# A change to a kernel

A Trainium2 kernel in Tile. Each change is traced through the code before it is run; then its result is given, and at the end why.

## The inputs

From the reference program:

~~~python
D_MODEL = 1024
BATCH = 1
SEQ = 512
DEPTH = 1
CONV_CH = D_MODEL // 2
CONV_WIDTH = 31
N_HEADS = 8
HEAD_DIM = 64
ATTN_WIDTH = N_HEADS * HEAD_DIM
D_FF = ((8 * D_MODEL // 3 + 255) // 256) * 256
Q_BLOCK = 128
EPS = 1e-6
COL_SIZES = (2 * CONV_CH,
             ATTN_WIDTH,
             ATTN_WIDTH,
             ATTN_WIDTH,
             N_HEADS,
             D_MODEL,
             D_MODEL)
IN_COLS = sum(COL_SIZES)
COL_SPLITS = tuple(int(s) for s in np.cumsum(COL_SIZES)[:-1])
kernel_name = "hybrid_conformer_conv_fox_attention_swiglu"
_drawn_inputs = setup_inputs
def setup_inputs(seed: int = 0) -> dict:
    key = jax.random.key(seed)
    ks = jax.random.split(key, 20)
    f32 = jnp.float32
    def nrm(k, shape, fan_in):
        return jax.random.normal(k, shape, f32) * fan_in ** -0.5
    def gain(k, shape):
        return 1.0 + 0.02 * jax.random.normal(k, shape, f32)
    return {
        "x": jax.random.normal(ks[0], (BATCH, SEQ, D_MODEL), f32),
        "g_mix": gain(ks[1], (DEPTH, D_MODEL)),
        "w_in": nrm(ks[2], (DEPTH, D_MODEL, IN_COLS), D_MODEL),
        "b_forget": jax.random.uniform(ks[3], (DEPTH, N_HEADS), f32, 2.0, 5.0),
        "w_dw": nrm(ks[4], (DEPTH, CONV_WIDTH, CONV_CH), CONV_WIDTH),
        "b_dw": 0.02 * jax.random.normal(ks[5], (DEPTH, CONV_CH), f32),
        "g_conv_ln": gain(ks[6], (DEPTH, CONV_CH)),
        "b_conv_ln": 0.02 * jax.random.normal(ks[7], (DEPTH, CONV_CH), f32),
        "w_conv_out": nrm(ks[8], (DEPTH, CONV_CH, D_MODEL), CONV_CH),
        "g_q": gain(ks[9], (DEPTH, HEAD_DIM)),
        "g_k": gain(ks[10], (DEPTH, HEAD_DIM)),
        "w_attn_out": nrm(ks[11], (DEPTH, ATTN_WIDTH, D_MODEL), ATTN_WIDTH),
        "w_out": nrm(ks[12], (DEPTH, D_MODEL, D_MODEL), D_MODEL),
        "g_ffn": gain(ks[13], (DEPTH, D_MODEL)),
        "w_ffn_in": nrm(ks[14], (DEPTH, D_MODEL, 2 * D_FF), D_MODEL),
        "w_ffn_out": nrm(ks[15], (DEPTH, D_FF, D_MODEL), D_FF),
    }
def setup_inputs(seed=0):
    import zlib
    import numpy as np
    out = dict(_drawn_inputs(seed))
    spreads = {}
    factors = {'g_mix': 5.522,
     'b_dw': 10.492,
     'g_conv_ln': 20.209,
     'b_conv_ln': 48.698,
     'g_q': 8.0,
     'g_k': 8.0,
     'g_ffn': 10.351}
    for name, (base, spread) in spreads.items():
        noise = np.random.default_rng([zlib.crc32(name.encode()), seed]).standard_normal(out[name].shape)
        drawn = base * np.exp(spread * noise) if base else spread * noise
        out[name] = __import__('jax').numpy.asarray(drawn.astype(out[name].dtype))
    for name, factor in factors.items():
        out[name] = (out[name] * factor).astype(out[name].dtype)
    return out
~~~

## The kernel

This version passes the check below.

~~~python
from contextlib import ExitStack, contextmanager
import concourse.bass as bass
import concourse.tile as tile
from concourse import mybir
from concourse._compat import with_exitstack
from concourse.masks import make_causal_mask, make_identity, make_upper_triangular
F32 = mybir.dt.float32
F32R = mybir.dt.float32r
BF16 = mybir.dt.bfloat16
AF = mybir.ActivationFunctionType
ALU = mybir.AluOpType
AX = mybir.AxisListType
P = 128
S = 512
NT = S // P
D = 1024
KT = D // P
CC = 512
NJ = CC // P
CW = 31
H = 8
HD = 64
AW = H * HD
DFF = 2816
NF = DFF // P
EPS = 1e-6
NEG = -1e30
A1, A2, Q0, K0, V0, GA0, GB0 = 0, 512, 1024, 1536, 2048, 2568, 3592
@with_exitstack
def hybrid_layer(ctx, tc, x, g_mix, w_in, b_forget, w_dw, b_dw, g_ln, b_ln, w_conv_out,
                 g_q, g_k, w_attn_out, w_out, g_ffn, w_ffn_in, w_ffn_out, out):
    nc = tc.nc
    A, G = nc.scalar, nc.gpsimd
    x, out = x[0], out[0]
    w_in, w_conv_out, w_attn_out = w_in[0], w_conv_out[0], w_attn_out[0]
    w_out, w_ffn_in, w_ffn_out = w_out[0], w_ffn_in[0], w_ffn_out[0]
    keep = ctx.enter_context(tc.tile_pool(name="keep", bufs=1))
    wp = ctx.enter_context(tc.tile_pool(name="wp", bufs=2))
    big = ctx.enter_context(tc.tile_pool(name="big", bufs=1))
    sm = ctx.enter_context(tc.tile_pool(name="sm", bufs=4))
    ps = ctx.enter_context(tc.tile_pool(name="ps", bufs=4, space=bass.MemoryType.PSUM))
    side = tc.alloc_tile_pool(name="side", bufs=1, side="right", reuse_waits="tile")
    ctx.enter_context(tc.manual_schedule())
    def acc(n=512):
        return ps.tile([P, n], F32, tag="acc", name="acc")
    def mx(n=512):
        return ps.tile([P, n], F32, tag="mx", name="mx")
    def slot(dt=F32, name="s2"):
        return big.tile([P, 542], dt, tag="s2", bufs=26, name=name)
    def g8(dt=F32, name="g8"):
        return side.tile([P, 4, 512], dt, tag="g8", bufs=5, name=name)
    def x4(dt=F32, name="x4"):
        return big.tile([P, D], dt, tag="x4", bufs=4, name=name)
    def wk(dt=F32, name="wk"):
        return big.tile([P, 512], dt, tag="wk", bufs=4, name=name)
    def split(hi, lo, src):
        A.copy(hi, src)
        V.tensor_tensor(lo, src, hi.bitcast(F32), op=ALU.subtract)
    class Line:
        now = 0
        threads = []
        pe = ve = 0.0
        margin = 1000
        filler = None
        @classmethod
        def pe_adds(cls, ns):
            cls.pe += ns
            while cls.filler and cls.ve <= cls.pe - cls.margin:
                ve = cls.ve
                if next(cls.filler, True):
                    cls.filler = None
                cls.ve += min(ve - cls.pe, 0)
        @classmethod
        def ve_adds(cls, ns):
            cls.ve = max(cls.ve, cls.pe) + ns
        @classmethod
        def spawn(cls, gen, delay=0, order=0):
            th = [cls.now + delay, gen, order]
            cls.threads.append(th)
            return th
        @classmethod
        def step(cls, th):
            try:
                th[0] = cls.now + next(th[1])
            except StopIteration:
                cls.threads.remove(th)
        @classmethod
        def tick(cls):
            cls.now += 1
            for th in sorted(cls.threads, key=lambda th: th[2]):
                while th in cls.threads and th[0] <= cls.now:
                    cls.step(th)
        @classmethod
        def join(cls, *ths):
            for th in ths:
                while th in cls.threads:
                    cls.pe = max(cls.pe, cls.ve)
                    cls.step(th)
    class Clocked:
        def __init__(self, engine, adds):
            self.engine, self.adds = engine, adds
        def __getattr__(self, name):
            f = getattr(self.engine, name)
            def call(out, *args, **kw):
                n = 1
                for d in out.shape[1:]:
                    n *= d
                self.adds(name, n, args)
                return f(out, *args, **kw)
            return call
    def v_adds(name, n, args):
        if name in ("tensor_reduce", "bn_stats"):
            n = 512
        Line.ve_adds((66 + n * (8 if name == "reciprocal" else 1)) / 0.96 + 20)
    def t_adds(name, n, args):
        if name == "transpose":
            Line.pe_adds(56 if args[0].dtype == F32R else 107)
        else:
            Line.pe_adds(max(n / 2.4, 107) if args[0].dtype == F32R else n / 0.6)
    V, T = Clocked(nc.vector, v_adds), Clocked(nc.tensor, t_adds)
    plan = []
    def add_group(w, kt, nk, c0, n, pair=None):
        first = len(plan)
        for k0 in range(0, kt, nk):
            plan.append(dict(w=w, k0=k0, nk=nk, c0=c0, n=n, pair=pair))
        return range(first, len(plan))
    ga1 = [add_group(w_in, KT, 4, A1 + j * P, P, A2 + j * P) for j in range(2)]
    ga2 = add_group(w_in, KT, 2, A1 + 256, 256, A2 + 256)
    gq = add_group(w_in, KT, 2, Q0, 512)
    gk = add_group(w_in, KT, 2, K0, 512)
    gv = [add_group(w_in, KT, 4, V0 + 256, 256 + H), add_group(w_in, KT, 4, V0, 256)]
    order_g = ((1, 0), (1, 1), (0, 0), (0, 1))
    gg = [add_group(w_in, KT, 2, (GA0, GB0)[wh] + g * 512, 512) for wh, g in order_g]
    gya = [add_group(w_attn_out, 4, 2, g * 512, 512) for g in range(2)]
    gyc = [add_group(w_conv_out, 4, 2, g * 512, 512) for g in range(2)]
    go = [add_group(w_out, KT, 2, c * 512, 512) for c in range(2)]
    RAW = 3
    by_dma = [*range(gq[0], gg[0][0]), *range(gg[1][0], gg[-1][-1] + 1)]
    loaded, ready = [], []
    def halves(d):
        return [(0, d["c0"])] + ([(d["n"], d["pair"])] if d["pair"] is not None else [])
    def w_rows(d, c0):
        rows = d["w"][d["k0"] * P:(d["k0"] + d["nk"]) * P, :].rearrange("(k p) c -> p k c", p=P)
        return rows[:, :, c0:c0 + d["n"]]
    def load(i):
        while len(loaded) <= min(i, len(plan) - 1):
            d = plan[len(loaded)]
            n = d["n"]
            cols = n * (1 if d["pair"] is None else 2)
            raw = wp.tile([P, d["nk"], cols], F32, tag="raw", bufs=RAW, name="wraw")
            for at, c0 in halves(d):
                nc.sync.dma_start(raw[:, :, at:at + n], w_rows(d, c0))
            loaded.append(raw)
    def prepare(i):
        while len(ready) <= min(i, len(plan) - 1):
            load(len(ready))
            raw = loaded[len(ready)]
            loaded[len(ready)] = None
            hi = wp.tile(list(raw.shape), F32R, tag="whi", bufs=3, name="whi")
            lo = wp.tile(list(raw.shape), F32R, tag="wlo", bufs=3, name="wlo")
            A.copy(hi, raw)
            if len(ready) in by_dma:
                d = plan[len(ready)]
                A.activation(lo, raw, AF.Copy, scale=-1.0)
                for at, c0 in halves(d):
                    G.dma_start(lo[:, :, at:at + d["n"]], w_rows(d, c0), accum_op=ALU.add)
            else:
                V.tensor_tensor(lo, raw, hi.bitcast(F32), op=ALU.subtract)
            ready.append((hi, lo))
    def chunk(i):
        prepare(i + 2)
        load(i + 2 + RAW)
        d = plan[i]
        return ready[i][0], ready[i][1], d["k0"], d["nk"]
    def mm3(o, l_hi, l_lo, r_hi, r_lo, first, last):
        T.matmul(o, l_hi, r_hi, start=first, stop=False)
        T.matmul(o, l_hi, r_lo, start=False, stop=False)
        T.matmul(o, l_lo, r_hi, start=False, stop=last)
    def t_block(o, ch, col, r_of, k_end, passes=(0, 1, 2), by_k=True):
        hi, lo, k0, nk = ch
        if by_k and passes == (0, 1, 2):
            order = [(kk, p) for kk in range(nk) for p in passes]
        else:
            order = [(kk, p) for p in passes for kk in range(nk)]
        for kk, p in order:
            T.matmul(o, (hi, hi, lo)[p][:, kk, col:col + P], r_of(k0 + kk)[p == 1],
                     start=k0 + kk == 0 and p == 0, stop=k0 + kk == k_end and p == 2)
    def t_group(group, cols, r_of, done, before=None):
        bank = [acc() for _ in cols]
        k_end = plan[group[-1]]["k0"] + plan[group[-1]]["nk"] - 1
        for i in group:
            ch = chunk(i)
            if before:
                before(i)
            for s, col in enumerate(cols):
                t_block(bank[s], ch, col, r_of, k_end)
                if i == group[-1]:
                    done(s, bank)
                Line.tick()
    def n_group(group, l_of, done, tail=1, accs=acc):
        n = plan[group[0]]["n"]
        bank = [accs(n) for _ in range(NT)]
        k_end = plan[group[-1]]["k0"] + plan[group[-1]]["nk"] - 1
        def one(ch, t):
            hi, lo, k0, nk = ch
            for kk in range(nk):
                l_hi, l_lo = l_of(k0 + kk, t)
                mm3(bank[t], l_hi, l_lo, hi[:, kk, :], lo[:, kk, :], k0 + kk == 0, k0 + kk == k_end)
        body, last = group[:len(group) - tail], group[len(group) - tail:]
        for i in body:
            ch = chunk(i)
            for t in range(NT):
                one(ch, t)
                Line.tick()
        prepare(last[0] + 2)
        load(last[0] + 2 + RAW)
        chs = [ready[i] + (plan[i]["k0"], plan[i]["nk"]) for i in last]
        todo = [(t, ch) for t in range(NT) for ch in chs]
        for t, ch in todo:
            one(ch, t)
            if t == NT - 1 and (tail == 1 or ch is not chs[-1]):
                prepare(last[0] + 3 + [c is ch for c in chs].index(True))
            if ch is chs[-1]:
                done(t, bank[t])
            Line.tick()
    def gain_row(g, queue):
        rows = [slot(name="grow")[0:1, :512] for _ in range(2)]
        for c, r_ in enumerate(rows):
            queue.dma_start(r_, g[:, c * 512:(c + 1) * 512])
        return rows
    def gain_bcast(row, bank):
        res = []
        for c in range(2):
            b_ = bank()
            T.matmul(b_, onesr.bitcast(F32)[0:1, :], row[c], start=True, stop=True)
            res.append(b_)
        return res
    xt = [x4(name=f"x{t}") for t in range(NT)]
    def load_x(t, queues):
        for c, queue in zip((0, 512), queues):
            queue.dma_start(xt[t][:, c:c + 512], x[t * P:(t + 1) * P, c:c + 512])
    load_x(0, (nc.sync, A))
    load_x(1, (nc.sync, A))
    row = gain_row(g_mix, nc.sync)
    onesr = keep.tile([P, P], F32R, name="onesr")
    V.memset(onesr.bitcast(F32), 1.0)
    ident = keep.tile([P, P], F32, name="ident")
    make_identity(nc, ident)
    nhalf = keep.tile([P, 32], F32, name="nhalf")
    V.memset(nhalf, -0.5)
    load(1)
    load_x(2, (nc.sync, nc.sync))
    load_x(3, (nc.sync, nc.sync))
    load(2)
    g_ps = gain_bcast(row, acc)
    hT_hi = side.tile([P, KT, S], F32R, name="hT_hi")
    hT_lo = side.tile([P, KT, S], F32R, name="hT_lo")
    def rstd(ss, scale, n=1):
        ms = sm.tile([P, n], F32, tag=f"ms{n}", bufs=4 if n == 1 else 2, name="ms")
        V.tensor_scalar(ms, ss, scale, EPS, op0=ALU.mult, op1=ALU.add)
        return power(ms, n)
    def power(ms, n=1):
        r = sm.tile([P, n], F32, tag=f"rs{n}", bufs=4 if n == 1 else 2, name="rs")
        G.tensor_tensor(r, ms, nhalf[:, :n], op=ALU.pow)
        return r
    def half(tl, c):
        return tl[:, c * 512:c * 512 + 512]
    def mean_sq(dst, tl, c):
        junk = wk(BF16, name="junk")
        A.activation(junk, half(tl, c), AF.Square, scale=D ** -0.5, accum_out=dst[:, c:c + 1])
    def rstd2(ms2):
        ms = sm.tile([P, 1], F32, tag="ms1", name="ms")
        V.scalar_tensor_tensor(ms, ms2[:, 0:1], EPS, ms2[:, 1:2], op0=ALU.add, op1=ALU.add)
        return power(ms)
    def x_stats(t, on_both=False):
        ms2 = sm.tile([P, 2], F32, tag="ms2", name="ms2")
        mean_sq(ms2, xt[t], 0)
        if on_both:
            xh = half(xt[t], 1)
            V.tensor_tensor_reduce(wk(name="junk_v"), xh, xh, 1.0 / D, 0.0, op0=ALU.mult, op1=ALU.add,
                                   accum_out=ms2[:, 1:2])
        else:
            mean_sq(ms2, xt[t], 1)
        return rstd2(ms2)
    def transpose4(src):
        pt = mx()
        for k in range(4):
            T.transpose(pt[:, k * P:(k + 1) * P], src[:, k * P:(k + 1) * P], ident)
        return pt
    def to_hT(t, c, pt, hi, lo):
        split(hi[:, c * 4:c * 4 + 4, t * P:(t + 1) * P], lo[:, c * 4:c * 4 + 4, t * P:(t + 1) * P],
              pt.rearrange("p (k c) -> p k c", c=P))
    def x_scale(t, c, inv):
        V.scalar_tensor_tensor(half(xt[t], c), half(xt[t], c), inv, g_ps[c], op0=ALU.mult, op1=ALU.mult)
    def x_rest(t):
        for c in range(2):
            x_scale(t, c, inv[t])
        yield 3
        for c in range(2):
            to_hT(t, c, transpose4(half(xt[t], c)), hT_hi, hT_lo)
    apad = [None] * NJ
    def conv_in(j, p1, p2, c0=0, n=S):
        sg = wk(name="sg")
        A.activation(sg[:, :n], p2, AF.Sigmoid)
        V.tensor_tensor(apad[j][:, 30 + c0:30 + c0 + n], p1, sg[:, :n], op=ALU.mult)
    for j in range(NJ):
        apad[j] = slot(name=f"apad{j}")
        G.memset(apad[j][:, :30], 0.0)
    def first_pairs(groups, r_hi, r_lo, late, done, early=None):
        (a0, a1), (b0, b1) = groups
        def ahead(i):
            prepare(i)
            load(i + RAW)
        ahead(a0)
        banks = {}
        for i, hf in ((a0, 0), (a1, 0), (b0, 0), (a0, 1), (a1, 1), (b0, 1), (b1, 0), (b1, 1)):
            if i in (a0, b0):
                banks[i, hf] = [(mx if (i, hf) == (b0, 1) else acc)(256) for _ in range(2)]
            bank = banks[i - plan[i]["k0"] // 4, hf]
            cs = slice(hf * 256, hf * 256 + 256)
            r_of = lambda k: (r_hi[:, k, cs], r_lo[:, k, cs])
            if (i, hf) == (a0, 1):
                late()
            passes = (0, 1, 2)
            ahead(i)
            ch = ready[i] + (plan[i]["k0"], plan[i]["nk"])
            if (i, hf) == (a0, 0):
                passes = (1, 2)
                for s in range(2):
                    t_block(bank[s], ch, s * P, r_of, KT - 1, (0,))
                if early:
                    early()
            if (i, hf) == (a1, 0):
                ahead(b0)
            for s in range(2):
                t_block(bank[s], ch, s * P, r_of, KT - 1, passes, by_k=hf == 1)
                if s and hf and i < b1:
                    ahead(b1 + (a0, a1, b0).index(i))
                if s and i in (a1, b1):
                    done(i == b1, bank, hf * 256, 256)
                Line.tick()
    inv = [x_stats(0, True), None, None, None]
    x_scale(0, 0, inv[0])
    pt0 = [transpose4(half(xt[0], 0))]
    inv[1] = x_stats(1, True)
    x_scale(1, 0, inv[1])
    x_scale(0, 1, inv[0])
    pt0.append(transpose4(half(xt[0], 1)))
    x_scale(1, 1, inv[1])
    to_hT(0, 0, pt0[0], hT_hi, hT_lo)
    pt1 = transpose4(half(xt[1], 0))
    prepare(0)
    to_hT(1, 0, pt1, hT_hi, hT_lo)
    to_hT(0, 1, pt0[1], hT_hi, hT_lo)
    def x_second():
        pt = transpose4(half(xt[1], 1))
        prepare(1)
        ms2 = sm.tile([P, 2], F32, tag="ms2", name="ms2")
        mean_sq(ms2, xt[2], 0)
        to_hT(1, 1, pt, hT_hi, hT_lo)
        mean_sq(ms2, xt[2], 1)
        inv[2] = rstd2(ms2)
        inv[3] = x_stats(3)
    x_th = [Line.spawn(x_rest(t), t - 2) for t in (2, 3)]
    first_pairs(ga1[:2], hT_hi, hT_lo, lambda: Line.join(*x_th),
                lambda j, bank, c0, n: conv_in(j, bank[0], bank[1], c0, n), x_second)
    identr = side.tile([P, P], F32R, name="identr")
    A.copy(identr, ident)
    prm_n = big.tile([34, CC], F32, tag="wk", bufs=4, name="prm_n")
    G.dma_start(prm_n[:CW, :], w_dw[0])
    G.dma_start(prm_n[CW:CW + 1, :], b_dw)
    G.dma_start(prm_n[CW + 1:CW + 2, :], g_ln)
    G.dma_start(prm_n[CW + 2:CW + 3, :], b_ln)
    gqk = side.tile([P, 2, HD], F32, name="gqk")
    G.dma_start(gqk[:, 0, :], g_q.broadcast_to([P, HD]))
    G.dma_start(gqk[:, 1, :], g_k.broadcast_to([P, HD]))
    bf = side.tile([P, H], F32, name="bf")
    G.dma_start(bf, b_forget.broadcast_to([P, H]))
    tri = big.tile([P, P], F32, tag="wk", bufs=4, name="tri")
    make_upper_triangular(nc, tri, 1.0, diag=True)
    mask = side.tile([P, S], F32, name="mask")
    G.memset(mask, 0.0)
    make_causal_mask(nc, mask[:, 384:512], NEG)
    trir = side.tile([P, P], F32R, name="trir")
    prm = side.tile([P, NJ, 34], F32, name="prm")
    h_r = lambda k: (hT_hi[:, k, :], hT_lo[:, k, :])
    h_l = lambda k, t: (hT_hi[:, k, t * P:(t + 1) * P], hT_lo[:, k, t * P:(t + 1) * P])
    pp = mx()
    for j in range(NJ):
        T.transpose(pp[:, j * 34:(j + 1) * 34], prm_n[:, j * P:(j + 1) * P], ident[:34, :34])
    V.tensor_copy(prm.rearrange("p j c -> p (j c)"), pp[:, :NJ * 34])
    A.copy(trir, tri)
    V.tensor_tensor(gqk[:, 0, :], gqk[:, 0, :], gqk[:, 1, :], op=ALU.mult)
    V.tensor_scalar(gqk[:, 0, :], gqk[:, 0, :], HD ** -0.5, None, op0=ALU.mult)
    cv = [slot(name=f"cv{j}") for j in range(NJ)]
    def conv():
        for js in ((0, 1), (2, 3)):
            for tap in range(CW):
                for j in js:
                    yield False
                    if tap == 0:
                        V.tensor_scalar(cv[j][:, :S], apad[j][:, 0:S], prm[:, j, 0:1], prm[:, j, CW:CW + 1],
                                        op0=ALU.mult, op1=ALU.add)
                    else:
                        V.scalar_tensor_tensor(cv[j][:, :S], apad[j][:, tap:tap + S], prm[:, j, tap:tap + 1],
                                               cv[j][:, :S], op0=ALU.mult, op1=ALU.add)
    Line.filler = conv()
    def conv_done(s, bank):
        if s % 2:
            conv_in(2 + s // 2, bank[s - 1], bank[s])
    t_group(ga2, [0, 256, 128, 384], h_r, conv_done)
    def qk_done(dst):
        def done(t, b):
            A.copy(dst[:, t, :], b)
        return done
    def qk_norm(dst, gain):
        ssh = sm.tile([P, NT * H], F32, tag="ssh", bufs=2, name="ssh")
        for t in range(NT):
            sq = wk(name="sq")
            A.activation(sq, dst[:, t, :], AF.Square)
            yield 1
            V.tensor_reduce(ssh[:, t * H:(t + 1) * H], sq.rearrange("p (h d) -> p h d", d=HD), axis=AX.X, op=ALU.add)
        inv = rstd(ssh, 1.0 / HD, NT * H)
        yield 8
        for t in range(NT):
            d3 = dst[:, t, :].rearrange("p (h d) -> p h d", d=HD)
            V.tensor_tensor(d3, d3, inv[:, t * H:(t + 1) * H].unsqueeze(2).to_broadcast([P, H, HD]), op=ALU.mult)
            if gain is not None:
                yield 1
                G.tensor_tensor(d3, d3, gain.unsqueeze(1).to_broadcast([P, H, HD]), op=ALU.mult)
            yield 1
    qn, kn = g8(name="qn"), g8(name="kn")
    n_group(gq, h_l, qk_done(qn))
    qn_th = Line.spawn(qk_norm(qn, gqk[:, 0, :]))
    n_group(gk, h_l, qk_done(kn))
    kn_th = Line.spawn(qk_norm(kn, None))
    vv = [[slot(F32R, "vv") for _ in range(2)] for _ in range(NT)]
    v4 = lambda t, g: vv[t][g][:, :512].rearrange("p (q b s d) -> p q b s d", b=2, s=2, d=HD)
    fz = side.tile([P, NT, H], F32, name="fz")
    def v_done(g):
        def done(t, b):
            raw = wk(name="v")
            n = 256 + H * g
            A.copy(raw[:, :n], b[:, :n])
            if g == 1:
                V.tensor_tensor(fz[:, t, :], raw[:, 256:256 + H], bf, op=ALU.add)
            src = raw[:, :256].rearrange("p (q b d) -> p q b d", b=2, d=HD)
            for odd in range(2):
                A.copy(v4(t, g)[:, :, odd, odd, :], src[:, :, odd, :])
            for odd in range(2):
                G.tensor_tensor(v4(t, g)[:, :, odd, 1 - odd, :], src[:, :, odd, :],
                                v4(t, g)[:, :, odd, odd, :].bitcast(F32), op=ALU.subtract)
        return done
    c_q = side.tile([P, NT, H, 2], F32R, name="c_q")
    c_k = side.tile([P, NT, H, 2], F32R, name="c_k")
    def forget():
        scr, scr_r = wk(name="scr"), wk(F32R, name="scr_r")
        part = lambda tl, i: tl[:, i * NT * H:(i + 1) * NT * H].rearrange("p (t h) -> p t h", h=H)
        az, e, t1, t2, sr, lf, pre, c_n = (part(scr, i) for i in range(8))
        V.tensor_scalar(az, fz, -1.0, None, op0=ALU.mult)
        V.tensor_tensor(az, az, fz, op=ALU.max)
        A.activation(e, az, AF.Exp, scale=-1.0)
        yield 2
        V.tensor_scalar(az, fz, 0.0, None, op0=ALU.min)
        V.tensor_scalar(t1, e, 2.0, None, op0=ALU.add)
        V.reciprocal(t1, t1)
        V.tensor_tensor(t1, t1, e, op=ALU.mult)
        V.tensor_tensor(t2, t1, t1, op=ALU.mult)
        V.tensor_scalar(sr, t2, 1.0 / 15, None, op0=ALU.mult)
        for n in (13, 11, 9, 7, 5, 3):
            V.scalar_tensor_tensor(sr, sr, 1.0 / n, t2, op0=ALU.add, op1=ALU.mult)
        V.scalar_tensor_tensor(sr, sr, 1.0, t1, op0=ALU.add, op1=ALU.mult)
        V.scalar_tensor_tensor(lf, sr, -2.0, az, op0=ALU.mult, op1=ALU.add)
        V.memset(pre[:, 0, :], 0.0)
        for t in range(1, NT):
            V.tensor_tensor(pre[:, t, :], pre[:, t - 1, :], lf[:, t - 1, :], op=ALU.add)
        lf_hi, lf_lo, pr_hi, pr_lo = (part(scr_r, i) for i in range(4))
        split(lf_hi, lf_lo, lf)
        split(pr_hi, pr_lo, pre)
        yield 7
        co = mx()[:, :NT * H]
        fl2 = lambda a_: a_.rearrange("p t h -> p (t h)")
        T.matmul(co, trir, fl2(lf_hi), start=True, stop=False)
        T.matmul(co, trir, fl2(lf_lo), start=False, stop=False)
        T.matmul(co, onesr, fl2(pr_hi), start=False, stop=False)
        T.matmul(co, onesr, fl2(pr_lo), start=False, stop=True)
        V.tensor_copy(c_n, co.rearrange("p (t h) -> p t h", h=H))
        split(c_q[:, :, :, 0], c_q[:, :, :, 1], c_n)
        V.tensor_scalar(c_k, c_q.bitcast(F32), -1.0, None, op0=ALU.mult)
    n_group(gv[0], h_l, v_done(1))
    fg_th = Line.spawn(forget())
    n_group(gv[1], h_l, v_done(0))
    sq_t, sk_t = [], []
    for i in range(2):
        a_ = side.tile([P, NT, 196], F32R, name=f"sq{i}")
        b_ = side.tile([P, NT, 132], F32R, name=f"sk{i}")
        G.memset(a_.bitcast(F32)[:, :, 194:196], 1.0)
        G.memset(b_.bitcast(F32)[:, :, 128:130], 1.0)
        sq_t.append(a_)
        sk_t.append(b_)
    OT = [None] * 4
    def h_split(h):
        hs = slice(h * HD, (h + 1) * HD)
        sq, sk = sq_t[h % 2], sk_t[h % 2]
        A.copy(sk[:, :, 64:128], kn[:, :, hs])
        A.copy(sq[:, :, 0:64], qn[:, :, hs])
        A.copy(sq[:, :, 64:128], sq[:, :, 0:64].bitcast(F32))
        G.tensor_tensor(sk[:, :, 0:64], kn[:, :, hs], sk[:, :, 64:128].bitcast(F32), op=ALU.subtract)
        G.tensor_tensor(sq[:, :, 128:192], qn[:, :, hs], sq[:, :, 0:64].bitcast(F32), op=ALU.subtract)
    def h_aug(h):
        G.tensor_copy(sq_t[h % 2][:, :, 192:194], c_q[:, :, h, :].bitcast(F32))
        G.tensor_copy(sk_t[h % 2][:, :, 130:132], c_k[:, :, h, :].bitcast(F32))
    def h_tr(src, c0, n, copy):
        pt = mx()
        for t in range(NT):
            T.transpose(pt[:n, t * P:(t + 1) * P].bitcast(F32R), src[:, t, c0:c0 + n], identr)
        o = slot(F32R, "qkt")
        copy(o[:n, :S], pt[:n, :])
        return o
    where = {0: (0, 0), 1: (1, 0), 2: (2, 0), 3: (2, 256)}
    def h_scores(ops):
        k1, q1, k2, q2 = ops
        banks = {3: mx(), 2: mx(), 1: mx()}
        banks[0] = banks[2]
        sp = {}
        for i in (3, 2, 0, 1):
            n = (i + 1) * P
            o = 384 if i == 0 else 0
            qs = slice(i * P, n)
            sp[i] = banks[i][:, o:o + n]
            T.matmul(sp[i], q1[:, qs], k1[:, :n], start=True, stop=False)
            T.matmul(sp[i], q2[:68, qs], k2[:68, :n], start=False, stop=True)
        probs = {}
        nms = {}
        rs_ = {}
        for i in (3, 2, 1, 0):
            n = (i + 1) * P
            pr = wk(name="p")
            nm = sm.tile([P, 1], F32, tag="nm", name="nm")
            V.tensor_tensor_reduce(pr[:, :n], sp[i], mask[:, 512 - n:], -1.0, 3.0e38,
                                   op0=ALU.add, op1=ALU.min, accum_out=nm)
            rsum = sm.tile([P, 1], F32, tag="rsum", name="rsum")
            A.activation(pr[:, :n], pr[:, :n], AF.Exp, bias=nm, scale=-1.0, accum_out=rsum)
            probs[i] = pr
            rs_[i] = rsum
        for i in (3, 2, 1, 0):
            n = (i + 1) * P
            rinv = sm.tile([P, 1], F32, tag="rinv", name="rinv")
            V.reciprocal(rinv, rs_[i])
            V.tensor_scalar(probs[i][:, :n], probs[i][:, :n], rinv, None, op0=ALU.mult)
        return probs
    def h_probsT(probs):
        banks = {}
        for b_, kbs in ((2, (2, 3)), (1, (1,)), (0, (0,))):
            pt = mx()
            for kb in kbs:
                o = where[kb][1]
                for i in range(kb, NT):
                    T.transpose(pt[:, o + (i - kb) * P:o + (i - kb + 1) * P], probs[i][:, kb * P:(kb + 1) * P], ident)
            n = (512, 384, 384)[b_]
            hi, lo = slot(F32R, "pth")[:, :n], slot(F32R, "ptl")[:, :n]
            split(hi, lo, pt[:, :n])
            banks[b_] = (hi, lo)
        return banks
    def h_out(h, banks):
        pv = mx()
        todo = [(kb, 0) for kb in range(NT)] + [(kb, 1) for kb in reversed(range(NT))]
        for kb, w in todo:
            b_, o = where[kb]
            part_ = banks[b_][w]
            n = S - kb * P
            first, last = (kb, w) == todo[0], (kb, w) == todo[-1]
            lv = vv[kb][h // 4][:, (h % 4) * P:(h % 4 + 1) * P]
            T.matmul(pv[:, kb * P:], lv, part_[:, o:o + n], start=first, stop=last)
        if h % 2 == 0:
            OT[h // 2] = big.tile([P, 2, S], F32R, tag="x4", bufs=4, name="OT")
        rs = slice((h % 2) * HD, (h % 2 + 1) * HD)
        rl = slice((1 - h % 2) * HD, (2 - h % 2) * HD)
        o_ = wk(name="o")
        A.copy(o_[rs, :], pv[rl, :])
        V.tensor_tensor(o_[rs, :], pv[rs, :], o_[rs, :], op=ALU.add)
        A.copy(OT[h // 2][rs, 0, :], o_[rs, :])
        G.tensor_tensor(OT[h // 2][rs, 1, :], o_[rs, :], OT[h // 2][rs, 0, :].bitcast(F32), op=ALU.subtract)
    def h_operands(h):
        sq, sk = sq_t[h % 2], sk_t[h % 2]
        k1 = h_tr(sk, 0, 128, A.copy)
        q1 = h_tr(sq, 0, 128, V.tensor_copy)
        yield 1
        k2 = h_tr(sk, 64, 68, A.copy)
        q2 = h_tr(sq, 128, 68, A.copy)
        if h + 1 < H:
            h_split(h + 1)
            h_aug(h + 1)
        return k1, q1, k2, q2
    def attention():
        while any(th in Line.threads for th in (qn_th, kn_th, fg_th)):
            yield 1
        h_split(0)
        h_aug(0)
        yield 5
        ops = yield from h_operands(0)
        yield 2
        probs = h_scores(ops)
        for h in range(H):
            yield 2
            if h + 1 < H:
                ops = yield from h_operands(h + 1)
                yield 2
            else:
                yield 1
            banks = h_probsT(probs)
            yield 2 if h else 3
            h_out(h, banks)
            if h + 1 < H:
                probs = h_scores(ops)
    att_th = Line.spawn(attention())
    gate = {}
    for (wh, g), grp in zip(order_g, gg):
        gt = g8(name="gate")
        gate[wh, g] = gt
        t_group(grp, [0, 128, 256, 384], h_r, lambda s, bank: A.copy(gt[:, s, :], bank[s]))
    aT = []
    def gate_sigmoid(wh):
        for g in range(2):
            for s in range(4):
                A.activation(gate[wh, g][:, s, :], gate[wh, g][:, s, :], AF.Sigmoid)
                yield s % 2
    def conv_norm():
        lnt = []
        def normalise(t):
            pt, mv, r = lnt[t]
            ln = slot(name="ln")[:, :S]
            V.tensor_scalar(ln, pt, mv[:, 0:1], r, op0=ALU.subtract, op1=ALU.mult)
            lnt[t] = ln
        for t in range(NT):
            pt = mx()
            for j in range(NJ):
                T.transpose(pt[:, j * P:(j + 1) * P], cv[j][:, t * P:(t + 1) * P], ident)
            st = sm.tile([P, 6], F32, tag="bst", name="bst")
            V.bn_stats(st, pt)
            mv = sm.tile([P, 2], F32, tag="mv", name="mv")
            V.bn_aggr(mv, st)
            lnt.append((pt, mv, rstd(mv[:, 1:2], 1.0)))
            if t:
                normalise(t - 1)
            yield 1
        normalise(NT - 1)
        yield 3
        for j in range(NJ):
            pt = mx()
            for t in range(NT):
                T.transpose(pt[:, t * P:(t + 1) * P], lnt[t][:, j * P:(j + 1) * P], ident)
            A.activation(cv[j][:, :S], pt, AF.Silu, bias=prm[:, j, CW + 2:CW + 3], scale=prm[:, j, CW + 1:CW + 2])
            hi, lo = slot(F32R, "aThi"), slot(F32R, "aTlo")
            split(hi[:, :S], lo[:, :S], cv[j][:, :S])
            aT.append((hi, lo))
            yield 1
    while Line.filler and not next(Line.filler, True):
        pass
    Line.filler = None
    sig_th = Line.spawn(gate_sigmoid(1))
    def ya_done(g):
        def done(s, bank):
            V.tensor_tensor(gate[1, g][:, s, :], bank[s], gate[1, g][:, s, :], op=ALU.mult)
        return done
    merged, m_ths = [], []
    def m_split(g, s, hi, lo):
        A.copy(hi[:, :S], gate[0, g][:, s, :])
        yield 1 + g
        V.tensor_tensor(lo[:, :S], gate[0, g][:, s, :], hi[:, :S].bitcast(F32), op=ALU.subtract)
    def yc_done(g):
        def done(s, bank):
            V.tensor_tensor(gate[0, g][:, s, :], bank[s], gate[0, g][:, s, :], op=ALU.mult)
            (V if g else G).tensor_tensor(gate[0, g][:, s, :], gate[0, g][:, s, :], gate[1, g][:, s, :], op=ALU.add)
            hi, lo = slot(F32R, "mhi"), slot(F32R, "mlo")
            merged.append((hi, lo))
            m_ths.append(Line.spawn(m_split(g, s, hi, lo), 1 - g))
        return done
    ot_r = lambda k: (OT[k][:, 0, :], OT[k][:, 1, :])
    at_r = lambda k: (aT[k][0][:, :S], aT[k][1][:, :S])
    cols4 = [0, 128, 256, 384]
    ln_th = Line.spawn(conv_norm())
    for g in range(2):
        t_group(gya[g], cols4, ot_r, ya_done(g), before=lambda i: Line.join(att_th) if i == gya[0][1] else None)
    Line.join(sig_th, ln_th)
    row = gain_row(g_ffn, G)
    Line.spawn(gate_sigmoid(0))
    for g in range(2):
        t_group(gyc[g], cols4, at_r, yc_done(g))
    x1 = []
    for t in range(NT):
        xx = x4(name=f"x1_{t}")
        G.dma_start(xx, x[t * P:(t + 1) * P, :])
        x1.append(xx)
    g_bc2 = []
    ms2 = [sm.tile([P, 2], F32, tag="ms2", name="ms2") for _ in range(NT)]
    norm_th = [None] * NT
    def o_done(c):
        def done(t, b):
            V.tensor_tensor(half(x1[t], c), half(x1[t], c), b, op=ALU.add)
            mean_sq(ms2[t], x1[t], c)
            if c == 0 and t == 2:
                Line.spawn(gain2(), 4)
            if c == 1:
                norm_th[t] = Line.spawn(norm2(t), 1, order=-t)
        return done
    def gain2():
        for b_ in gain_bcast(row, mx):
            g_bc2.append(slot(name="gffn")[:, :S])
            A.copy(g_bc2[-1], b_)
        yield 0
    m_l = lambda k, t: (merged[k][0][:, t * P:(t + 1) * P], merged[k][1][:, t * P:(t + 1) * P])
    Line.join(*m_ths)
    side.release()
    side = tc.alloc_tile_pool(name="ffn", bufs=1, side="right", reuse_waits="tile")
    KH = KT // 2
    NP = NF // 2
    def f4(dt=F32, name="f4"):
        return side.tile([P, KH, 256], dt, tag="f4", bufs=22, name=name)
    op_n = [0]
    def wp4(dt=F32R, name="wo"):
        tag = ("raw", "whi", "wlo")[op_n[0] % 3]
        op_n[0] += 1
        return wp.tile([P, KH, 256], dt, tag=tag, bufs=3, name=name)
    def raw4(dt=F32R, name="wo"):
        return wp.tile([P, KH, 256], dt, tag="raw", bufs=3, name=name)
    def w_quarter(m, u, c):
        c0 = u * DFF + m * 256
        return w_ffn_in[c * 512:(c + 1) * 512, c0:c0 + 256].rearrange("(k p) c -> p k c", p=P)
    WHERE = {"A11": (0, 0), "A12": (0, 1), "A21": (1, 0), "A22": (1, 1)}
    wq = {}
    def f_load(m, key):
        if m >= NP:
            return
        wq[m, key] = t = f4(name="w" + key)
        nc.sync.dma_start(t, w_quarter(m, *WHERE[key]))
    def f_sum(m, key):
        if key == "S1":
            wq[m, key] = f4(name="wS1")
            V.tensor_tensor(wq[m, key], wq[m, "A21"], wq[m, "A22"], op=ALU.add)
            return
        a, b, o = {"S2": ("S1", "A11", "A11"), "S3": ("A11", "A21", "A21"), "S4": ("A12", "A11", "A12")}[key]
        V.tensor_tensor(wq[m, o], wq[m, a], wq[m, b], op=ALU.subtract)
    SRC = {1: "A11", 2: "A12", 3: "A12", 4: "A22", 5: "S1", 6: "A11", 7: "A21"}
    ops_ = {}
    def w_neg(m, p, alloc=wp4):
        lo = alloc(F32R, "wl")
        ops_[m, p] = [None, lo]
        A.activation(lo, wq[m, SRC[p]], AF.Copy, scale=-1.0)
        G.dma_start(lo, w_quarter(m, *WHERE[SRC[p]]), accum_op=ALU.add)
    def w_hi(m, p, alloc=wp4):
        hi = alloc(F32R, "wh")
        A.copy(hi, wq[m, SRC[p]])
        ops_.setdefault((m, p), [None, None])[0] = hi
    def w_lo(m, p, alloc=wp4):
        hi, lo = ops_[m, p][0], alloc(F32R, "wl")
        ops_[m, p][1] = lo
        V.tensor_tensor(lo, wq[m, SRC[p]], hi.bitcast(F32), op=ALU.subtract)
    seq = [(0, 1), (0, 2), (1, 1), (1, 2),
           (0, 5), (0, 6), (1, 5), (0, 7), (1, 6), (0, 4), (1, 7), (0, 3), (2, 1), (1, 4), (2, 2), (1, 3)]
    for m in range(2, NP):
        if m + 1 < NP:
            seq += [(m, 5), (m, 6), (m + 1, 1), (m, 7), (m + 1, 2), (m, 4), (m, 3)]
        else:
            seq += [(m, 6), (m, 5), (m, 7), (m, 3), (m, 4)]
    at = {s_: n for n, s_ in enumerate(seq)}
    NS = len(seq)
    todo = [[] for _ in range(NS)]
    def plan_for(m, p, lead, fn, *args):
        if (m, p) in at:
            todo[max(at[m, p] - lead, 0)].append((fn, args))
    B11, B21, B22, T1, T2, T3, T4 = range(7)
    B_OF = {1: B11, 2: B21, 3: B22, 4: T4, 5: T1, 6: T2, 7: T3}
    bop = {}
    def b_op(q):
        if q not in bop:
            bop[q] = f4(F32R, "bh"), f4(F32R, "bl")
        return bop[q]
    for m, key in ((0, "A11"), (0, "A12"), (1, "A11"), (1, "A12"), (0, "A21"), (0, "A22"), (1, "A21"), (1, "A22")):
        f_load(m, key)
    def k4(t):
        return t[:, :S].rearrange("p (k c) -> p k c", c=P)
    h_raw = {}
    def norm2(t):
        inv = rstd2(ms2[t])
        yield 1
        hh = [wk(name="h2"), wk(name="h2")]
        th, pos = divmod(t, 2)
        cs = slice(pos * P, pos * P + P)
        def scale(c):
            V.scalar_tensor_tensor(hh[c], half(x1[t], c), inv, g_bc2[c], op0=ALU.mult, op1=ALU.mult)
        def turn(c):
            pt = transpose4(hh[c])
            h_raw[t, c] = k4(slot(name="hr"))
            A.copy(h_raw[t, c], k4(pt))
        def b_hi(q, src):
            A.copy(b_op(q)[0][:, :, cs], src)
        def b_lo(q, src):
            hi, lo = b_op(q)
            V.tensor_tensor(lo[:, :, cs], src, hi[:, :, cs].bitcast(F32), op=ALU.subtract)
        def sub(o, a, b):
            V.tensor_tensor(o, a, b, op=ALU.subtract)
        scale(0)
        scale(1)
        if th == 0:
            for c, q in ((0, B11), (1, B21)):
                yield 2
                turn(c)
                b_hi(q, h_raw[t, c])
                b_lo(q, h_raw[t, c])
            return
        yield 1000
        turn(0)
        t1 = h_raw[t - 2, 0]
        sub(t1, h_raw[t, 0], t1)
        yield 1000
        turn(1)
        b_hi(T1, t1)
        yield 1000
        b22 = h_raw[t, 1]
        t2, t3, t4 = k4(slot(name="t2")), h_raw[t, 0], h_raw[t - 2, 1]
        sub(t2, b22, t1)
        b_lo(T1, t1)
        b_hi(T2, t2)
        yield 1000
        sub(t3, b22, t3)
        b_lo(T2, t2)
        b_hi(T3, t3)
        yield 1000
        sub(t4, t4, t2)
        b_lo(T3, t3)
        b_hi(T4, t4)
        yield 1000
        b_hi(B22, b22)
        b_lo(T4, t4)
        b_lo(B22, b22)
    act = [None] * NF
    X, Y, Z = {}, {}, {}
    def product(m, p):
        hi, lo = ops_.pop((m, p))
        bh, bl = bop[B_OF[p]]
        new = p in (1, 2, 5)
        if p == 1:
            X[m] = acc()
        elif p == 2:
            Z[m] = mx()
        elif p == 5:
            Y[m] = mx()
        o = Z[m] if p == 2 else Y[m] if p in (3, 5) else X[m]
        for f in range(2):
            fs = slice(f * P, f * P + P)
            for w in range(3):
                for k in range(KH):
                    first = new and f + w + k == 0
                    T.matmul(o[:, f * 256:f * 256 + 256], (hi, hi, lo)[w][:, k, fs], (bh, bl, bh)[w][:, k, :],
                             start=first, stop=w == 2 and k == KH - 1, skip_group_check=not (new and f == 0))
    c11, c12, c22 = {}, {}, {}
    def combine(m, p):
        if p == 1:
            c11[m] = wk(name="c11")
            A.copy(c11[m], X[m])
        elif p == 2:
            V.tensor_tensor(c11[m], Z[m], c11[m], op=ALU.add)
            A.activation(c11[m], c11[m], AF.Silu)
        elif p == 5:
            c22[m] = slot(name="c22")[:, :S]
            A.copy(c22[m], Y[m])
        elif p == 6:
            c12[m] = wk(name="c12")
            A.copy(c12[m], X[m])
        elif p == 7:
            V.tensor_tensor(c22[m], X[m], c22[m], op=ALU.add)
        elif p == 4:
            for i in range(2):
                if act[2 * m + i] is None:
                    act[2 * m + i] = slot(name="act")[:, :S]
                hs = slice(i * 256, i * 256 + 256)
                V.tensor_tensor(act[2 * m + i][:, :256], c11[m][:, hs], X[m][:, hs], op=ALU.mult)
        elif p == 3:
            V.tensor_tensor(c12[m], Y[m], c12[m], op=ALU.add)
            A.activation(c12[m], c12[m], AF.Silu)
            for i in range(2):
                if act[2 * m + i] is None:
                    act[2 * m + i] = slot(name="act")[:, :S]
                hs = slice(i * 256, i * 256 + 256)
                V.tensor_tensor(act[2 * m + i][:, 256:], c12[m][:, hs], c22[m][:, hs], op=ALU.mult)
    def prep_first():
        yield 0
        for m, p in ((0, 1), (0, 2), (1, 1), (1, 2)):
            w_hi(m, p, f4)
            w_lo(m, p, f4)
            yield 2
        for m in range(2):
            for key in ("S1", "S3", "S2", "S4"):
                f_sum(m, key)
                yield 1
    def prep_5():
        yield 0
        w_hi(0, 5, raw4)
        w_lo(0, 5, raw4)
    def one(n):
        product(*seq[n])
        combine(*seq[n])
    down, acts = {}, {}
    def d_rows(k):
        return w_ffn_out[k * P:(k + 1) * P, :]
    def down_load(k):
        if k < NF:
            raw = wp.tile([P, D], F32, tag="raw", bufs=3, name="wd")
            nc.sync.dma_start(raw, d_rows(k))
            down[k] = raw
    def down_split(k):
        if k < NF:
            raw = down[k]
            hi = wp.tile([P, D], F32R, tag="whi", bufs=3, name="wdh")
            lo = wp.tile([P, D], F32R, tag="wlo", bufs=3, name="wdl")
            split(hi, lo, raw)
            down[k] = hi, lo
    def act_split(k):
        if k < NF:
            hi, lo = f4(F32R, "ah"), f4(F32R, "al")
            hi, lo = (t.rearrange("p k c -> p (k c)")[:, :S] for t in (hi, lo))
            split(hi, lo, act[k])
            acts[k] = hi, lo
    for m in range(NP):
        if m > 1:
            plan_for(m, 2, 5, w_neg, m, 2)
            plan_for(m, 2, 2, w_hi, m, 2)
            plan_for(m, 1, 2, w_hi, m, 1)
            plan_for(m, 1, 2, w_lo, m, 1)
        plan_for(m, 4, 5, w_neg, m, 4)
        plan_for(m, 4, 2, w_hi, m, 4)
        if m > 1:
            plan_for(m, 5, 4, f_sum, m, "S1")
            plan_for(m, 5, 4, f_sum, m, "S3")
            plan_for(m, 5, 3, f_sum, m, "S2")
            plan_for(m, 5, 3, f_sum, m, "S4")
        for p in (5, 6, 7, 3):
            if (m, p) != (0, 5):
                lead = 3 if at[m, p] < 8 else 2
                plan_for(m, p, lead, w_hi, m, p)
                plan_for(m, p, lead, w_lo, m, p)
    loads = {4: [(2, "A11")], 5: [(2, "A12")], 7: [(2, "A21")], 8: [(2, "A22")], 11: [(3, "A12")], 12: [(3, "A11")]}
    for m in range(2, NP - 1):
        loads[at[m, 6] - 2] = [(m + 1, "A21"), (m + 1, "A22")]
        loads[at[m, 7] - 2] = [(m + 2, "A12")]
        loads[at[m, 4] - 2] = [(m + 2, "A11")]
    first_th = Line.spawn(prep_first(), 3)
    n_group(go[0], m_l, o_done(0), accs=mx)
    fifth_th = Line.spawn(prep_5(), 6)
    n_group(go[1], m_l, o_done(1), tail=3)
    Line.join(first_th, fifth_th, norm_th[0], norm_th[1])
    n2, n3 = (lambda: Line.step(norm_th[2])), (lambda: Line.step(norm_th[3]))
    tokens = {1: (n3, n2, n2), 2: (n3, n3, n2), 3: (n3, n2), 4: (n3, n2), 5: (n3,), 6: (n2, n3)}
    for n in range(NS):
        for th in tokens.get(n, ()):
            th()
        for fn, args in todo[n]:
            fn(*args)
        for m, key in loads.get(n, ()):
            f_load(m, key)
        one(n)
        if n >= NS - 4:
            i = n - NS + 4
            if i < 3:
                down_load(i)
            if i > 0:
                down_split(i - 1)
            if i > 1:
                act_split(i - 2)
    banks = [(acc, acc, mx, mx)[i % 4]() for i in range(8)]
    for k in range(NF):
        down_load(k + 3)
        if k > 0:
            down_split(k + 2)
        act_split(k + 2)
        hi, lo = down[k]
        for i in range(8):
            t, c = divmod(i, 2)
            ts, cs = slice(t * P, (t + 1) * P), slice(c * 512, (c + 1) * 512)
            mm3(banks[i], acts[k][0][:, ts], acts[k][1][:, ts], hi[:, cs], lo[:, cs], k == 0, k == NF - 1)
            if k == NF - 1:
                V.tensor_tensor(x1[t][:, cs], x1[t][:, cs], banks[i], op=ALU.add)
                nc.sync.dma_start(out[t * P:(t + 1) * P, cs], x1[t][:, cs])
    side.release()
_INS = ["x", "g_mix", "w_in", "b_forget", "w_dw", "b_dw", "g_conv_ln", "b_conv_ln", "w_conv_out",
        "g_q", "g_k", "w_attn_out", "w_out", "g_ffn", "w_ffn_in", "w_ffn_out"]
_OUTS = [((1, 512, 1024), "float32")]
def kernel(**inputs):
    import numpy as _np
    import concourse.bacc as _bacc
    from concourse.bass_utils import run_bass_kernel_spmd as _run
    nc = _bacc.Bacc("TRN2", target_bir_lowering=False, num_devices=1)
    arrays, args = {}, []
    for name in _INS:
        a = _np.ascontiguousarray(inputs[name])
        arrays[f"in_{name}_dram"] = a
        args.append(nc.dram_tensor(f"in_{name}_dram", a.shape, mybir.dt.from_np(a.dtype), kind="ExternalInput").ap())
    for i, (shape, dtype) in enumerate(_OUTS):
        dt = mybir.dt.from_np(_np.dtype(dtype))
        args.append(nc.dram_tensor(f"out_{i}_dram", shape, dt, kind="ExternalOutput").ap())
    with tile.TileContext(nc) as tc:
        hybrid_layer(tc, *args)
    r = _run(nc, [arrays], core_ids=[0])
    return r.results[0]["out_0_dram"]
~~~

## The check

Each version is built for the chip and then run in the instruction-level simulator with its race detector on. The run must end, and the outputs must be finite and agree with the reference within bounds. A version can fail by a data race, a semaphore race, a deadlock, NaN or inf, wrong values, a read of memory that it has not written, or a refusal by the build. The simulator fills memory that was never written with NaN and refuses most reads of bytes that still belong to an earlier tile. Tile gives a tile its slot at its first write; tiles of one tag take their slots in the order in which the code first writes them, while other ready work may be reordered; a deadlock over slots is found when the kernel is built.

## Change 1, to the kernel above

~~~diff
--- before.py
+++ after.py
@@ -239,9 +239,11 @@
     def load_x(t, queues):
         for c, queue in zip((0, 512), queues):
             queue.dma_start(xt[t][:, c:c + 512], x[t * P:(t + 1) * P, c:c + 512])
+    g_row = g8(name="grow")
+    nc.sync.dma_start(g_row[0:1, 0:2, :], g_mix.rearrange("o (c n) -> o c n", c=2))
+    row = [g_row[0:1, c, :] for c in range(2)]
     load_x(0, (nc.sync, A))
     load_x(1, (nc.sync, A))
-    row = gain_row(g_mix, nc.sync)
     onesr = keep.tile([P, P], F32R, name="onesr")
     V.memset(onesr.bitcast(F32), 1.0)
     ident = keep.tile([P, P], F32, name="ident")
@@ -342,9 +344,9 @@
     inv = [x_stats(0, True), None, None, None]
     x_scale(0, 0, inv[0])
     pt0 = [transpose4(half(xt[0], 0))]
-    inv[1] = x_stats(1, True)
+    inv[1] = x_stats(1)
+    x_scale(0, 1, inv[0])
     x_scale(1, 0, inv[1])
-    x_scale(0, 1, inv[0])
     pt0.append(transpose4(half(xt[0], 1)))
     x_scale(1, 1, inv[1])
     to_hT(0, 0, pt0[0], hT_hi, hT_lo)
@@ -439,16 +441,13 @@
     fz = side.tile([P, NT, H], F32, name="fz")
     def v_done(g):
         def done(t, b):
-            raw = wk(name="v")
-            n = 256 + H * g
-            A.copy(raw[:, :n], b[:, :n])
             if g == 1:
-                V.tensor_tensor(fz[:, t, :], raw[:, 256:256 + H], bf, op=ALU.add)
-            src = raw[:, :256].rearrange("p (q b d) -> p q b d", b=2, d=HD)
+                V.tensor_tensor(fz[:, t, :], b[:, 256:256 + H], bf, op=ALU.add)
+            src = b[:, :256].rearrange("p (q b d) -> p q b d", b=2, d=HD)
             for odd in range(2):
                 A.copy(v4(t, g)[:, :, odd, odd, :], src[:, :, odd, :])
             for odd in range(2):
-                G.tensor_tensor(v4(t, g)[:, :, odd, 1 - odd, :], src[:, :, odd, :],
+                V.tensor_tensor(v4(t, g)[:, :, odd, 1 - odd, :], src[:, :, odd, :],
                                 v4(t, g)[:, :, odd, odd, :].bitcast(F32), op=ALU.subtract)
         return done
     c_q = side.tile([P, NT, H, 2], F32R, name="c_q")
@@ -475,9 +474,10 @@
         for t in range(1, NT):
             V.tensor_tensor(pre[:, t, :], pre[:, t - 1, :], lf[:, t - 1, :], op=ALU.add)
         lf_hi, lf_lo, pr_hi, pr_lo = (part(scr_r, i) for i in range(4))
+        yield 3
         split(lf_hi, lf_lo, lf)
         split(pr_hi, pr_lo, pre)
-        yield 7
+        yield 4
         co = mx()[:, :NT * H]
         fl2 = lambda a_: a_.rearrange("p t h -> p (t h)")
         T.matmul(co, trir, fl2(lf_hi), start=True, stop=False)
@@ -893,7 +893,7 @@
         for m in range(2):
             for key in ("S1", "S3", "S2", "S4"):
                 f_sum(m, key)
-                yield 1
+                yield 1 + m
     def prep_5():
         yield 0
         w_hi(0, 5, raw4)
@@ -937,7 +937,7 @@
             plan_for(m, 5, 3, f_sum, m, "S4")
         for p in (5, 6, 7, 3):
             if (m, p) != (0, 5):
-                lead = 3 if at[m, p] < 8 else 2
+                lead = 5 if at[m, p] < 8 else 2
                 plan_for(m, p, lead, w_hi, m, p)
                 plan_for(m, p, lead, w_lo, m, p)
     loads = {4: [(2, "A11")], 5: [(2, "A12")], 7: [(2, "A21")], 8: [(2, "A22")], 11: [(3, "A12")], 12: [(3, "A11")]}
@@ -953,20 +953,25 @@
     n2, n3 = (lambda: Line.step(norm_th[2])), (lambda: Line.step(norm_th[3]))
     tokens = {1: (n3, n2, n2), 2: (n3, n3, n2), 3: (n3, n2), 4: (n3, n2), 5: (n3,), 6: (n2, n3)}
     for n in range(NS):
+        early = n < 3
+        if early:
+            for fn, args in todo[n]:
+                fn(*args)
         for th in tokens.get(n, ()):
             th()
-        for fn, args in todo[n]:
-            fn(*args)
+        if not early:
+            for fn, args in todo[n]:
+                fn(*args)
         for m, key in loads.get(n, ()):
             f_load(m, key)
         one(n)
-        if n >= NS - 4:
-            i = n - NS + 4
+        if n >= NS - 5:
+            i = n - NS + 5
             if i < 3:
                 down_load(i)
-            if i > 0:
+            if 0 < i < 4:
                 down_split(i - 1)
-            if i > 1:
+            if 1 < i < 4:
                 act_split(i - 2)
     banks = [(acc, acc, mx, mx)[i % 4]() for i in range(8)]
     for k in range(NF):
~~~

### Trace

1. The hunks, in order.
- `g_row = g8(...)`: the gain row moves from two `s2` slots to one `g8` slot (tag `g8`, 5 bufs) and is loaded by one sync DMA.
- `x_stats(1)` now squares both halves on ScalarE; `x_scale(0, 1, ...)` moves ahead of `x_scale(1, 0, ...)`.
- `v_done`: the `wk` staging copy is gone, the `acc` bank is read directly, and the subtraction goes from GpSimd to VectorE.
- `forget`: `yield 7` becomes `yield 3`, the two splits, then `yield 4`.
- `prep_first`: `yield 1 + m`.
- `lead = 5` instead of 3 for products with `at[m, p] < 8`: tags `raw`, `whi`, `wlo`, 3 bufs each.
- For `n < 3`, `todo[n]` runs before the `norm2` tokens.
- The down-projection warm-up starts at `NS - 5` instead of `NS - 4`.

2. Gain row. `g_mix.rearrange("o (c n) -> o c n", c=2)` is [1, 2, 512], matching `g_row[0:1, 0:2, :]`. Each `row[c]` is [1, 512] at partition 0, a legal fp32 moving operand against `onesr[0:1, :]`. Does a seventh `g8` tile starve the gates? The tiles are grow, qn, kn and four gates. Grow's last readers are the two `gain_bcast` matmuls, long before qn. Only the fourth gate waits, for qn or kn, as it did with six tiles. Their last use is in `h_split(7)`, about 49 ticks after the gates begin, and the fourth gate's first write is at about tick 60. The row is written before it is read, so this closes.

3. Statistics. `mean_sq(ms2, xt[t], 1)` writes `ms2[:, 1:2]`, scaled by `D ** -0.5` before squaring, so the value equals the old 1/D sum. It takes one BF16 `wk` tile where the V form took one F32 `wk` tile. `x_scale(0, 1, inv[0])` still comes after the reads of that half in `x_stats(0, True)` and before `transpose4(half(xt[0], 1))`. Nothing fails here.

4. `v_done`. The bank is 264 columns wide for `gv[0]` and 256 for `gv[1]`; `b[:, 256:264]` is read only when `g == 1`. Each V instruction has one PSUM input and one SBUF input, and the PSUM page allows VectorE one tensor from PSUM. Had the subtraction stayed on GpSimd it would be illegal; it moved to `V`. The views are [128, 2, 64] on each side. ScalarE and VectorE read the same bank, but the second needs the first's output, and Tile orders same-bank pairs. The extra `ve_adds` only shifts the conv filler, whose remainder is drained before `conv_norm`. Could the filler reach `apad[2]` too early? It needs 62 steps of about 622 ns first, some 38 us, against about 20 us of matmul in `ga2`, and `ve` is at least `pe` when it starts, because `V.tensor_copy` has just run. That closes.

5. `forget` totals 2 + 3 + 4 = 9 ticks, the same as 2 + 7, so attention starts on the same tick. `scr` and `scr_r` have less competition for `wk`, because the `v` tiles are gone. `prep_first` runs its pairs at ticks 3, 5, 7, 9, m = 0 sums at 11 to 14 and m = 1 sums at 15, 17, 19, 21; `Line.join(first_th, ...)` covers any remainder. `wq[0, "S1"]` exists at tick 11, before `prep_5` at about tick 22. Both are sound.

6. Lead change. `seq` begins (0,1), (0,2), (1,1), (1,2), (0,5), (0,6), (1,5), (0,7), (1,6). The entries affected are (0,6) at 5, (1,5) at 6 and (0,7) at 7, since (0,5) is excluded. They were prepared at n = 2, 3, 4; now n = 0, 1, 2. Which slots do they take? `wp4` rotates `("raw", "whi", "wlo")[op_n[0] % 3]` starting from 0; `prep_first` uses `f4` and `prep_5` uses `raw4`, neither of which advances `op_n`. The earliest other `todo` entry is `w_neg(0, 4)` at 9 - 5 = 4. Hence:
- n = 0: (0,6) hi takes `raw`, lo takes `whi`.
- n = 1: (1,5) hi takes `wlo`, lo takes `raw`.
- n = 2: (0,7) hi takes `whi`, lo takes `wlo`.

7. Occupancy of `raw`, 3 slots. `prep_5` placed (0,5) hi and lo there through `raw4`, both read by `product(0, 5)` at n = 4. (0,6) hi is the third, read until n = 5. So (1,5) lo at n = 1 is a fourth `raw` tile. Its first write is `V.tensor_tensor(lo, wq[m, SRC[p]], hi.bitcast(F32), ...)`, and it must wait for a slot that the PE frees no earlier than the product at n = 4.

8. Is that only a stall? `product(0, 5)` reads `bop[T1]`, both column halves. Those come from `norm_th[2]` and `norm_th[3]`. After the tail of `go[1]`, thread 3 stands at its `yield 1` and thread 2 at its first `yield 1000`. At n = 1 the tokens (n3, n2, n2) give thread 3's two `scale` operations, then thread 2's `sub` and `b_hi(T1)`. At n = 2 (n3, n3, n2) gives thread 3's `sub` and `b_hi(T1)`, and thread 2's `b_lo(T1, t1)`. At n = 3 the n3 token gives thread 3's `b_lo(T1, t1)`. The `scale`, `sub` and `b_lo` operations are all VectorE instructions.

9. With `early = n < 3`, `todo[1]` is issued before the tokens of n = 1, so the blocked `w_lo(1, 5)` is ahead of all of these on VectorE. The skill's PSUM page describes the VectorE queue as strict FIFO. The cycle is: V's `w_lo(1, 5)` waits for a `raw` slot; the slot waits for PE's `product(0, 5)`; that waits for V's `b_lo(T1)`, behind the blocked write.

10. Is the cycle new? In the passing code (1,5) was prepared at n = 3, after that trip's tokens. The last `b_lo(T1)` was then already issued, so the wait for n = 4's product resolved. Could the order be changed to escape? `tc.manual_schedule()` is entered at the top and the code places every V operation by hand. Its definition is not printed, so strict code order is taken from that use. Under that order no schedule avoids the cycle.

11. Remaining places. (0,7) at n = 2 takes the second `whi` and `wlo` slots of this sequence, so it does not block by itself. The warm-up gives loads 0, 1, 2 at i = 0, 1, 2, splits 0, 1, 2 at i = 1, 2, 3 and act splits 0, 1 at i = 2, 3. The final loop resumes at `down_load(3)`, `act_split(2)` and, for k = 1, `down_split(3)`: nothing is skipped or doubled.

12. The earlier hunks close on values, operands and lifetimes. The slot cycle over `raw` is certain once code order is kept, and the build can find it before anything runs. The forecast is a deadlock at the first write of (1,5)'s `lo`; the remaining doubt is whether the scheduler might move V work past it.

Verdict before the run: it deadlocks (chance of passing: 9 in 100).

### Result

The version deadlocked.

~~~text
DeadlockException: Deadlock detected!
Tile wl_3722 (needed by I-3723, InstTensorTensor from kernel.py::109) is waiting for a slot of tag 'raw' of pool 'wp' (bufs=3); all of that tag's slots are held by wh_3545, wh_3689, wl_3547.
If the tiles on a line above must be live at the same time, raise bufs= for their tag or give some of them another tag.
  line 1007, in kernel: with tile.TileContext(nc) as tc:
~~~

## Trying a fix

Steps 7 to 9 found it: `wl_3722` is (1,5)'s `lo`; `wh_3545` and `wl_3547` are (0,5)'s pair, `wh_3689` is (0,6)'s `hi`. The longer lead exposed this. That `lo` needs a slot independent of `product(0, 5)`; `whi` has one spare, keeping `lead = 5`.

~~~diff
--- before.py
+++ after.py
@@ -720,5 +720,5 @@
     op_n = [0]
     def wp4(dt=F32R, name="wo"):
-        tag = ("raw", "whi", "wlo")[op_n[0] % 3]
+        tag = "whi" if op_n[0] == 3 else ("raw", "whi", "wlo")[op_n[0] % 3]
         op_n[0] += 1
         return wp.tile([P, KH, 256], dt, tag=tag, bufs=3, name=name)
~~~

Through n = 2 the tags hold three `raw`, three `whi` and two `wlo` tiles, so no VectorE write waits ahead of the tokens. The later rotation is unchanged. `w_neg(0, 4)` waits in `raw` for `product(0, 5)`, whose inputs are issued by then. `w_neg(2, 2)` and the earlier down splits also wait, each on a product whose inputs precede it. A fault elsewhere in the change remains possible; passing is likelier. Chance of passing: 82 in 100.

The patched version passed the check.

The run confirms that one operand moved to `whi` ends the deadlock; the patched version was not run on a chip. The patch cures the fault: the blocked write no longer needs a slot whose release depends on later VectorE work. It keeps `lead = 5`, but `w_neg(0, 4)`, which found a free `whi` slot before the change, now waits in `raw`. Restoring `lead = 3` is another place, untested. No run tested the other hunks alone.

## Why change 1 failed

The deciding rule is in the check: a tile gets its slot at its first write, and a full tag makes that write wait for a release. In code order, such a wait is safe only if the release needs nothing queued behind the write on its engine. Before the change (1,5) was prepared at n = 3, after that trip's tokens had issued the last `b_lo(T1, t1)`, so its wait could end.

On a chip. The build stops while the instructions are being ordered, so no program exists and nothing reaches a chip.

The trace in hindsight. The forecast was right. Steps 6 to 9 decided it, and they hold. One clause of step 4 is too broad: the `fz` add and the ScalarE copies need nothing from each other, nor do the second ScalarE copy and the first subtraction, so only Tile's ordering of same-bank pairs keeps those apart. Step 10 rested on the unprinted definition of `tc.manual_schedule()`; the result settles that doubt for this case, since no VectorE work that the slot's release needs was moved past the blocked write. The hunks closed in steps 2 to 5 and 11 stand also in the patched version, so its pass agrees with those steps. Whether `lead = 5` without `early` would deadlock was not run; the code order says it would, because the tokens of n = 2 and n = 3 still come after the write at n = 1.

To carry over. When a tile's first write is moved earlier, count the live tiles of its tag there, including those placed by other helpers. Where the tag is full, check that the work that frees a slot needs, directly or through other engines, no instruction queued behind that write on the same engine.
